# A change to a kernel

A Trainium2 kernel in Tile for eight cores. Each change is traced through the code before it is run; then its result is given, and at the end why.

## The inputs

From the reference program:

~~~python
D_MODEL = 1024
BATCH = 1
SEQ = 512
DEPTH = 1
N_META = 16
BLOCK = 128
N_PAD = BLOCK - N_META
EPS = 1e-6
N_BRANCH = 4
SB_DIM = 64
SB_HEADS = D_MODEL // 128
SB_W = SB_HEADS * SB_DIM
RET_QK = 64
RET_V = 128
RET_HEADS = D_MODEL // 256
RET_QK_W = RET_HEADS * RET_QK
RET_V_W = RET_HEADS * RET_V
RW_DIM = 64
RW_HEADS = D_MODEL // 128
RW_W = RW_HEADS * RW_DIM
RW_W_LORA = 64
RW_A_LORA = 64
RW_V_LORA = 32
RW_G_LORA = 128
RW_IN = 3 * RW_W + RW_W_LORA + RW_A_LORA + RW_G_LORA
RW_LN_EPS = 64e-5
SW_DIM = 64
SW_QH = D_MODEL // 128
SW_KVH = SW_QH // 4
SW_G = SW_QH // SW_KVH
SW_Q_W = SW_QH * SW_DIM
SW_KV_W = SW_KVH * SW_DIM
WINDOW = 128
D_FF = 4 * D_MODEL
IN_SIZES = (SB_W, SB_W, SB_W,
            RET_QK_W, RET_QK_W, RET_V_W, RET_V_W,
            RW_IN,
            SW_Q_W, SW_KV_W, SW_KV_W,
            N_BRANCH * D_MODEL)
N_IN = 3 * SB_W + 2 * RET_QK_W + 2 * RET_V_W + RW_IN + SW_Q_W + 2 * SW_KV_W + N_BRANCH * D_MODEL
~~~

The reference program's inputs, by name, type and shape, before any split over the cores:

~~~text
x: bfloat16 [1, 512, 1024]
meta: bfloat16 [16, 1024]
norm1_g: bfloat16 [1, 1024]
w_in: bfloat16 [1, 1024, 9728]
rw_mu: bfloat16 [1, 1792]
rw_w0: bfloat16 [1, 512]
rw_w2: bfloat16 [1, 64, 512]
rw_a0: bfloat16 [1, 512]
rw_a2: bfloat16 [1, 64, 512]
rw_g2: bfloat16 [1, 128, 512]
rw_kk: bfloat16 [1, 512]
rw_ka: bfloat16 [1, 512]
rw_rk: bfloat16 [1, 8, 64]
rw_ln_g: bfloat16 [1, 512]
rw_ln_b: bfloat16 [1, 512]
rw_v0: bfloat16 [0, 512]
rw_v1: bfloat16 [0, 1024, 32]
rw_v2: bfloat16 [0, 32, 512]
sw_qn_g: bfloat16 [1, 64]
sw_kn_g: bfloat16 [1, 64]
sw_sink: bfloat16 [1, 8]
p_sb: bfloat16 [1, 512, 1024]
p_ret: bfloat16 [1, 512, 1024]
p_rw: bfloat16 [1, 512, 1024]
p_sw: bfloat16 [1, 512, 1024]
w_o: bfloat16 [1, 1024, 1024]
norm2_g: bfloat16 [1, 1024]
w_up: bfloat16 [1, 1024, 4096]
w_down: bfloat16 [1, 4096, 1024]
~~~

## The kernel

This version passes the check below.

~~~python
from contextlib import contextmanager
import numpy as np
import ml_dtypes
import concourse.bass as bass
import concourse.tile as tile
from concourse import mybir
BF = mybir.dt.bfloat16
F32 = mybir.dt.float32
U16 = mybir.dt.uint16
A = mybir.AluOpType
AF = mybir.ActivationFunctionType
AX = mybir.AxisListType
ALL8 = ("core_a", "core_b", "hbm")
GROUPS = [list(range(8))]
C0 = -0.5 * float(np.exp(-0.5))
NEG = -1.0e30
def input_shard_spec():
    last = (None, None, ALL8)
    vec = (None, ALL8)
    return {
        "rw_w0": vec, "rw_a0": vec, "rw_kk": vec, "rw_ka": vec, "rw_ln_g": vec, "rw_ln_b": vec,
        "rw_w2": last, "rw_a2": last, "rw_g2": last, "rw_rk": (None, ALL8, None),
        "sw_sink": vec,
        "p_sb": last, "p_ret": last, "p_rw": last, "p_sw": last,
        "w_up": last, "w_down": last,
    }
def _tables():
    bf = ml_dtypes.bfloat16
    s = np.arange(128)[:, None]
    t = np.arange(128)[None, :]
    ident = np.eye(128, dtype=np.float32)
    strict = (s < t).astype(np.float32)
    incl = (s <= t).astype(np.float32)
    cb = np.concatenate([ident, -strict, incl, strict, incl], axis=1).astype(bf)
    lev = []
    for l in range(7):
        b = 1 << l
        same = (s // (2 * b)) == (t // (2 * b))
        lev.append((same & (s % (2 * b) < b) & (t % (2 * b) >= b)))
    cm = np.zeros((128, 7, 2, 64), np.uint16)
    for l in range(7):
        b = 1 << l
        hi = (np.arange(128) // b) % 2 == 1
        cm[:, l, 0] = lev[l].T[:, ~hi]
        cm[:, l, 1] = lev[l][:, hi]
    cm = cm.reshape(128, -1)
    bias = np.full((8, 128, 288), NEG, np.float32)
    p = np.arange(128)[:, None]
    j = np.arange(128)[None, :]
    for h in range(8):
        sl = 2.0 ** (-8.0 * (h + 1) / 8)
        bias[h, :, 0:128] = np.where(p - j >= 0, -sl * (p - j), NEG)
        bias[h, :, 144:160] = 0.0
        bias[h, :, 160:288] = np.where(p + 128 - j < 128, -sl * (p + 128 - j), NEG)
    tm = np.zeros((128, 2, 129), np.float32)
    tt = np.arange(129)[None, :]
    tm[:, 1] = (s < tt).astype(np.float32) - (s < 64).astype(np.float32)
    tm[:, 0] = tm[:, 1] * (s >= 112)
    dec = np.zeros((8, 2, 528), np.float64)
    i = np.arange(528) - 264
    for c in range(8):
        g = np.log(1.0 - 2.0 ** (-5.0 - (c // 2)))
        dec[c, 0] = np.exp(g * i)
        dec[c, 1] = np.exp(-g * i) * 0.125
    return cb, cm, ident, bias, dec.astype(np.float32), tm.reshape(128, 258)
def build(tc, ins, outs, dbg=None):
    nc = tc.nc
    cb_np, cm_np, id_np, bias_np, dec_np, tm_np = _tables()
    d_cb = nc.inline_tensor(cb_np, name="t_cb")
    d_cm = nc.inline_tensor(cm_np, name="t_cm")
    d_id = nc.inline_tensor(id_np, name="t_id")
    d_bias = nc.inline_tensor(bias_np, name="t_bias")
    d_dec = nc.inline_tensor(dec_np, name="t_dec")
    d_tm = nc.inline_tensor(tm_np, name="t_tm")
    d_cs = nc.inline_tensor(tm_np.sum(0, keepdims=True).astype(ml_dtypes.bfloat16), name="t_cs")
    pid = nc.sync.partition_id()
    with tc.sbuf_pool(name="sb", bufs=1) as P, tc.psum_pool(name="ps", bufs=1) as PP:
        def sb(shape, dt, name, tag=None, bufs=1):
            return P.tile(shape, dt, name=name, tag=tag or name, bufs=bufs)
        cnt = [0]
        def pair(tag="B"):
            return bank(tag=tag + "0"), bank(tag=tag + "1")
        def bank(dt=F32, tag="bank"):
            cnt[0] += 1
            return PP.tile([128, 512] if dt == F32 else [128, 1024], dt, name=f"pk{cnt[0]}", tag=tag, bufs=2 if tag == "bank" else 1)
        turn = [0]
        def any_bank(dt=F32):
            turn[0] += 1
            return bank(dt, ("bank", "mix", "B0", "B1", "bank", "rwk", "A0", "A1")[turn[0] % 8])
        pinned = [False]
        last = [None]
        def behind(ins, prev):
            tc.add_manual_dep(ins.ins, prev.ins.name, mybir.DependencyInfo(mybir.DependencyClass.NoSync, mybir.DependencyReason.DATA), reason="order")
        def pin(ins):
            if pinned[0]:
                if last[0] is not None:
                    behind(ins, last[0])
                last[0] = ins
            return ins
        def mm(out, lhsT, rhs, start=True, stop=True):
            return pin(nc.tensor.matmul(out, lhsT, rhs, start=start, stop=stop))
        def tp(out, in_, idn):
            return pin(nc.tensor.transpose(out, in_, idn))
        @contextmanager
        def later(n=3000):
            was = pinned[0]
            pinned[0] = False
            with tc.high_priority(offset=-n):
                yield
            pinned[0] = was
        dma = nc.sync.dma_start
        onesb = sb([128, 1], BF, "onesb")
        nc.vector.memset(onesb[:], 1.0)
        warm = sb([128, 1], BF, "warm")
        nc.scalar.activation(warm[:], onesb[:], AF.Tanh)
        wz = sb([128, 512], BF, "wz")
        nc.vector.memset(wz[:], 0.0)
        pwz = bank(tag="mix")
        for i in range(18):
            nc.tensor.matmul(pwz[:], wz[:, 0:128], wz[:], start=True, stop=True)
        X = sb([128, 4, 1024], BF, "X")
        FR = sb([128, 4, 1024], BF, "FR")
        XM = sb([128, 1024], BF, "XM")
        nc.vector.memset(XM[:], 0.0)
        xr = ins["x"][0].rearrange("(b p) d -> p b d", p=128)
        g1b = FR[:, 2]
        dma(X[:, 0], xr[:, 0])
        dma(XM[112:128, :], ins["meta"][:, :])
        nc.scalar.dma_start(g1b, ins["norm1_g"][0].partition_broadcast(128))
        dma(X[:, 1], xr[:, 1])
        CB = sb([128, 640], BF, "CB")
        ident = CB[:, 0:128]
        mask4 = CB[:, 128:640]
        nc.scalar.dma_start(ident, d_cb[:, 0:128])
        dma(X[:, 2], xr[:, 2])
        dma(X[:, 3], xr[:, 3])
        wi = ins["w_in"][0].rearrange("(k p) n -> p k n", p=128)
        WZ = sb([128, 8, 640], BF, "WZ")
        WT = sb([128, 8, 512], BF, "WT")
        WG = sb([128, 8, 4, 128], BF, "WG")
        WV2 = sb([128, 8, 64], BF, "WV2")
        def wseg(dst, off):
            dma(dst, wi[:, :, bass.ds(off, dst.shape[-1])])
        PV = sb([128, 16], BF, "PV")
        PL = sb([128, 16], BF, "PL")
        PF = sb([128, 16], F32, "PF")
        nc.vector.memset(PV[:], 0.0)
        nc.vector.memset(PL[:], 0.0)
        mu = ins["rw_mu"][0]
        def pcol(q, t, c, lo, hi, src):
            q(t[lo:hi, c:c + 1], src.unsqueeze(1))
        sd = nc.scalar.dma_start
        gp = nc.gpsimd.dma_start
        W2X = sb([65, 64], BF, "W2X")
        A2X = sb([128, 64], BF, "A2X")
        pcol(gp, PV, 1, 0, 128, mu[1536:1664])
        pcol(gp, PV, 4, 0, 64, ins["rw_a0"][0])
        pcol(gp, PV, 5, 0, 64, ins["rw_kk"][0])
        pcol(gp, PV, 6, 0, 64, ins["rw_ka"][0])
        sd(W2X[0:64, :], ins["rw_w2"][0])
        sd(W2X[64:65, :], ins["rw_w0"][:, :])
        sd(A2X[64:128, :], ins["rw_a2"][0])
        dma(WZ[:, :, 128:384], wi[:, :, 4608:4864])
        pcol(dma, PV, 0, 0, 64, mu[bass.ds(pid * 64, 64)])
        pcol(dma, PV, 0, 64, 128, mu[bass.ds(pid * 64 + 512, 64)])
        wseg(WZ[:, :, 0:64], pid * 64 + 3072)
        wseg(WZ[:, :, 64:128], pid * 64 + 3584)
        TM = sb([128, 2, 129], F32, "TM")
        dma(TM[:], d_tm[:, :].rearrange("p (a t) -> p a t", a=2))
        CSX = sb([65, 2, 129], BF, "CSX")
        dma(CSX[64:65], d_cs[:, :].rearrange("p (a t) -> p a t", a=2))
        dma(mask4, d_cb[:, 128:640])
        wseg(WT[:, :, 448:512], pid * 64 + 4096)
        BR = sb([128, 6, 64], BF, "BR")
        dma(BR[:, 0], mu[bass.ds(pid * 64 + 1024, 64)].partition_broadcast(128))
        CM = sb([128, 7, 2, 64], U16, "CM")
        dma(CM[:], d_cm[:, :].rearrange("p (l a t) -> p l a t", l=7, a=2))
        wseg(WZ[:, :, 512:576], pid * 64)
        wseg(WZ[:, :, 576:640], pid * 64 + 512)
        wseg(WZ[:, :, 384:448], (pid // 2) * 64 + 1536)
        wseg(WZ[:, :, 448:512], (pid // 2) * 64 + 1792)
        DEC = sb([128, 528], F32, "DEC")
        for q in range(2):
            dma(DEC[64 * q:64 * q + 64, :], d_dec[bass.ds(pid, 1), q, :][0].partition_broadcast(64))
        wseg(WT[:, :, 0:64], pid * 64 + 1024)
        wseg(WT[:, :, 64:128], (pid // 4) * 64 + 5504)
        wseg(WT[:, :, 128:192], pid * 64 + 2048)
        wseg(WT[:, :, 192:256], (pid // 2) * 128 + (1 - pid % 2) * 64 + 2048)
        wseg(WT[:, :, 256:320], pid * 64 + 2560)
        wseg(WT[:, :, 320:384], pid * 64 + 4864)
        wseg(WT[:, :, 384:448], (pid // 4) * 64 + 5376)
        SWB = sb([128, 288], F32, "SWB")
        IDF = sb([128, 128], F32, "IDF")
        dma(IDF[:], d_id[:, :])
        dma(SWB[:], d_bias[bass.ds(pid, 1), :, :][0])
        for b in range(4):
            wseg(WG[:, :, b], pid * 128 + 5632 + 1024 * b)
        PW = sb([128, 2, 8, 128], BF, "PW")
        for p0, j0, n in ((0, 0, "p_sb"), (64, 0, "p_ret"), (64, 1, "p_rw"), (0, 1, "p_sw")):
            dma(PW[p0:p0 + 64, j0], ins[n][0].rearrange("(r p) n -> p r n", p=64))
        XO = sb([64, 1024], BF, "XO")
        dma(XO[:], ins["x"][0, bass.ds(pid * 64, 64), :])
        WU = sb([128, 8, 512], BF, "WU")
        dma(WU[:], ins["w_up"][0].rearrange("(k p) n -> p k n", p=128))
        WD = sb([128, 32, 128], BF, "WD")
        dma(WD[:], ins["w_down"][0].rearrange("(k p) n -> p k n", p=128))
        PM = sb([128, 8], F32, "PM")
        mh = sb([128, 16], F32, "mh")
        nc.gpsimd.memset(mh[:], -0.5)
        hT = sb([128, 8, 641], BF, "hT")
        nc.gpsimd.memset(hT[:, :, 0:113], 0.0)
        th = sb([65, 640], BF, "th")
        nc.gpsimd.memset(th[:], 0.0)
        nc.gpsimd.memset(th[64:65, :], 1.0)
        ssx = sb([128, 5], F32, "ssx")
        junk = FR[:, 3]
        rsx = sb([128, 5], F32, "rsx")
        pinned[0] = True
        hc = {}
        pza = zt_ps = None
        hi_ = {}
        def h_stat(c):
            src = XM[:] if c == 0 else X[:, c - 1]
            nc.scalar.activation(junk, src, AF.Square, accum_out=ssx[:, c:c + 1])
            v = nc.vector.tensor_scalar(out=ssx[:, c:c + 1], in0=ssx[:, c:c + 1], scalar1=1.0 / 1024, scalar2=1e-6, op0=A.mult, op1=A.add)
            if c > 1:
                behind(v, hi_[c - 2])
            return nc.gpsimd.tensor_tensor(out=rsx[:, c:c + 1], in0=ssx[:, c:c + 1], in1=mh[:, 0:1], op=A.pow)
        def h_block(c):
            src = XM[:] if c == 0 else X[:, c - 1]
            H = FR[:, c % 2]
            hi_[c] = nc.vector.scalar_tensor_tensor(out=H, in0=src, scalar=rsx[:, c:c + 1], in1=g1b, op0=A.mult, op1=A.mult)
            pt = bank(BF)
            for k in range(8):
                tp(pt[:, k * 128:(k + 1) * 128], H[:, k * 128:(k + 1) * 128], ident)
            pv = pt[:].rearrange("p (k t) -> p k t", k=8)
            if c == 0:
                behind(nc.vector.tensor_copy(hT[:, :, 113:129], pv[:, :, 112:128]), hi_[0])
            else:
                nc.scalar.copy(hT[:, :, 1 + 128 * c:129 + 128 * c], pv)
        def z_block(ps, col, c):
            main, meta = ps
            o = meta[:, 0:16] if c == 0 else main[:, 128 * c - 128:128 * c]
            lo, hi = (113, 129) if c == 0 else (128 * c + 1, 128 * c + 129)
            for k in range(8):
                mm(o, WZ[:, k, col:col + 128], hT[:, k, lo:hi], start=(k == 0), stop=(k == 7))
        pwa = pair("A")
        prk = pair("B")
        h_stat(0)
        for c in range(5):
            if c < 4:
                lastpow = h_stat(c + 1)
            h_block(c)
            if c > 0:
                z_block(pwa, 128, c - 1)
                z_block(prk, 0, c - 1)
        lasth = hi_[4]
        z_block(pwa, 128, 4)
        z_block(prk, 0, 4)
        with tc.issue_after(lastpow.ins):
            pcol(gp, PL, 0, 0, 128, mu[1664:1792])
            pcol(gp, PL, 1, 0, 64, ins["rw_rk"][0, 0])
            gp(BR[:, 1], ins["rw_ln_g"][0].partition_broadcast(128))
            gp(BR[:, 2], ins["rw_ln_b"][0].partition_broadcast(128))
            gp(BR[:, 3], ins["sw_qn_g"][0].partition_broadcast(128))
            gp(BR[:, 4], ins["sw_kn_g"][0].partition_broadcast(128))
            gp(BR[:, 5, 0:1], ins["sw_sink"][0].partition_broadcast(128))
            G2 = sb([128, 64], BF, "G2")
            gp(G2[:], ins["rw_g2"][0])
            N2 = sb([128, 8], BF, "N2")
            gp(N2[:], ins["norm2_g"][0].rearrange("(k p) -> p k", p=128))
            onesf = sb([128, 528], F32, "onesf")
            nc.gpsimd.memset(onesf[:], 1.0)
            KR = sb([64, 5, 2, 128], BF, "KR")
            BK = sb([64, 5, 2, 128], BF, "BK")
            sqk = sb([64, 640], BF, "sqk")
            rkp = sb([64, 640], BF, "rkp")
            for tt in (KR, BK):
                nc.gpsimd.memset(tt[:, 0, :, 0:112], 0.0)
            nc.gpsimd.memset(sqk[:, 0:112], 0.0)
            nc.gpsimd.memset(rkp[:, 0:112], 0.0)
            T = sb([128, 5, 128], BF, "T")
            TT = sb([128, 5, 128], BF, "TT")
            XS = sb([128, 5, 128], BF, "XS")
            nc.gpsimd.memset(XS[:], 0.0)
            for tt in (T, TT):
                nc.gpsimd.tensor_copy(tt[:], ident.unsqueeze(1).to_broadcast([128, 5, 128]))
        def shift_mix(ps, m, m1, out):
            main, meta = ps
            t = sb([128, 528], F32, f"smt{cnt[0]}", "smt", 2)
            nc.scalar.activation(t[:, 0:16], meta[:, 0:16], AF.Identity, scale=m1)
            nc.scalar.activation(t[:, 16:528], main[:], AF.Identity, scale=m1)
            nc.vector.tensor_copy(out[:, 0:1], t[:, 0:1])
            nc.vector.scalar_tensor_tensor(out=out[:, 1:17], in0=meta[:, 0:16], scalar=m, in1=t[:, 1:17], op0=A.mult, op1=A.add)
            nc.vector.scalar_tensor_tensor(out=out[:, 17:528], in0=main[:, 0:511], scalar=m, in1=t[:, 17:528], op0=A.mult, op1=A.add)
        with tc.issue_after(lasth.ins):
            nc.vector.tensor_copy(PF[:], PV[:])
            nc.vector.tensor_scalar(out=PM[:, 0:3], in0=PF[:, 0:3], scalar1=-1.0, scalar2=1.0, op0=A.mult, op1=A.add)
            nc.vector.tensor_scalar(out=PM[:, 3:5], in0=PF[:, 3:5], scalar1=0.5, scalar2=None, op0=A.mult)
            nc.vector.tensor_scalar(out=PM[:, 5:6], in0=PF[:, 6:7], scalar1=0.5, scalar2=None, op0=A.mult)
            nc.vector.tensor_scalar(out=PM[:, 6:7], in0=PF[:, 6:7], scalar1=-0.5, scalar2=1.0, op0=A.mult, op1=A.add)
            wv2f = sb([128, 64], BF, "wv2f")
            WV1 = sb([128, 8, 64], BF, "WV1")
            nc.vector.tensor_scalar(out=wv2f[:], in0=BR[:, 0], scalar1=-1.0, scalar2=1.0, op0=A.mult, op1=A.add)
            nc.vector.tensor_tensor(out=WV2[:], in0=WT[:, :, 448:512], in1=BR[:, 0].unsqueeze(1).to_broadcast([128, 8, 64]), op=A.mult)
            nc.vector.tensor_tensor(out=WV1[:], in0=WT[:, :, 448:512], in1=wv2f[:].unsqueeze(1).to_broadcast([128, 8, 64]), op=A.mult)
        VR = sb([128, 5, 64], BF, "VR")
        V4 = sb([128, 5, 256], BF, "V4")
        QK = sb([128, 5, 128], F32, "QK")
        sbg = sb([128, 4, 64], BF, "sbg")
        tbg = sb([128, 4, 64], F32, "tbg")
        GT = sb([128, 4, 512], BF, "GT")
        YT = sb([128, 2, 512], BF, "YT")
        YP = ((0, 0), (64, 0), (64, 1), (0, 1))
        def flip(src, bidx, tag="mix"):
            pt = bank(BF, tag)
            for i in range(4):
                tp(pt[0:64, i * 128:i * 128 + 128], src[:, i], ident)
            p0, j0 = YP[bidx]
            nc.scalar.copy(YT[p0:p0 + 64, j0], pt[0:64, 0:512])
        def rv():
            pv_ = bank()
            for c in range(5):
                for k in range(8):
                    mm(pv_[:, c * 64:c * 64 + 64], hT[:, k, 1 + c * 128:129 + c * 128], WV1[:, k], start=(k == 0), stop=False)
                    if k % 4 == 3:
                        yield
                for k in range(8):
                    mm(pv_[:, c * 64:c * 64 + 64], hT[:, k, c * 128:128 + c * 128], WV2[:, k], start=False, stop=(k == 7))
                    if k % 4 == 3:
                        yield
            nc.scalar.copy(VR[:], pv_[:, 0:320].rearrange("p (c e) -> p c e", c=5))
        def zt(ps, col):
            for k in range(8):
                mm(ps[:], WZ[:, k, col:col + 128], hT[:, k, 129:641], start=(k == 0), stop=(k == 7))
                yield
        def zmeta(o, col):
            for k in range(8):
                mm(o, WZ[:, k, col:col + 128], hT[:, k, 113:129], start=(k == 0), stop=(k == 7))
        def tok(c):
            pw = bank()
            for k in range(8):
                mm(pw[:, 0:448], hT[:, k, 1 + c * 128:129 + c * 128], WT[:, k, 0:448], start=(k == 0), stop=(k == 7))
                yield
            nc.scalar.copy(V4[:, c], pw[:, 0:256])
            nc.scalar.copy(QK[:, c], pw[:, 320:448])
            if c > 0:
                nc.scalar.activation(tbg[:, c - 1], pw[:, 256:320], AF.Tanh, scale=0.5)
                nc.vector.scalar_tensor_tensor(out=sbg[:, c - 1], in0=tbg[:, c - 1], scalar=1.0, in1=pw[:, 256:320], op0=A.add, op1=A.mult)
        def gate(b):
            pz = bank()
            for k in range(8):
                mm(pz[:], WG[:, k, b], hT[:, k, 129:641], start=(k == 0), stop=(k == 7))
                yield
            nc.scalar.activation(GT[:, b], pz[:], AF.Tanh, scale=0.5)
        cgd = sb([128, 528], BF, "cgd")
        sg = sb([128, 528], BF, "sg")
        PLF = sb([128, 4], F32, "PLF")
        lg = sb([128, 4, 64], F32, "lg")
        qb = sb([128, 4, 64], F32, "qb")
        zg = sb([128, 528], BF, "zg")
        def rw_gate():
            ps = bank()
            yield from zt(ps, 256)
            nc.scalar.copy(zg[:, 16:528], ps[:])
            behind(nc.vector.tensor_copy(PLF[:, 0:1], PL[:, 0:1]), mark[0])
            behind(nc.vector.tensor_scalar(out=PLF[:, 1:2], in0=PL[:, 0:1], scalar1=-1.0, scalar2=1.0, op0=A.mult, op1=A.add), mark[0])
            nc.vector.tensor_scalar(out=cgd[:], in0=zg[:], scalar1=PLF[:, 1:2], scalar2=None, op0=A.mult)
            nc.vector.scalar_tensor_tensor(out=cgd[:, 1:528], in0=zg[:, 0:527], scalar=PLF[:, 0:1], in1=cgd[:, 1:528], op0=A.mult, op1=A.add)
            nc.scalar.activation(cgd[:], cgd[:], AF.Tanh, scale=0.5)
            nc.gpsimd.tensor_scalar(out=sg[:], in0=cgd[:], scalar1=0.5, scalar2=0.5, op0=A.mult, op1=A.add)
            nc.gpsimd.tensor_tensor(out=rkp[:, 112:640], in0=cr, in1=kp[:], op=A.mult)
        def rw_bonus(tag):
            pgt = bank(tag=tag)
            for i in range(4):
                mm(pgt[:, i * 64:i * 64 + 64], sg[:, 16 + i * 128:144 + i * 128], G2[:])
            for c in range(1, 5):
                mm(pgt[:, 256 + c:257 + c], rkp[:, c * 128:(c + 1) * 128], PL[0:64, 1:2])
            bon = sb([128, 4], F32, "bon")
            nc.vector.tensor_copy(bon[:], pgt[:, 257:261])
            pgv = pgt[:, 0:256].rearrange("p (c e) -> p c e", c=4)
            for i in range(4):
                nc.vector.scalar_tensor_tensor(out=qb[:, i], in0=VR[:, i + 1], scalar=bon[:, i:i + 1], in1=BR[:, 2], op0=A.mult, op1=A.add)
            nc.vector.tensor_tensor(out=lg[:], in0=pgv, in1=BR[:, 1].unsqueeze(1).to_broadcast([128, 4, 64]), op=A.mult)
            nc.vector.tensor_tensor(out=qb[:], in0=pgv, in1=qb[:], op=A.mult)
        qT = sb([64, 640], BF, "sbq")
        kT = sb([64, 640], BF, "sbk")
        SBT = sb([128, 2, 1281], F32, "SBT")
        Am = [sb([128, 640], BF, f"sba{i}") for i in range(4)]
        AT = [sb([128, 640], BF, f"sbt{i}") for i in range(2)]
        def sb_a(i, tag):
            n = 128 * (i + 1)
            m = min(512, 16 + n)
            w, s, a = SBT[:, i % 2, 0:640], SBT[:, i % 2, 640:1281], Am[i]
            nc.gpsimd.memset(a[:, 0:112], 0.0)
            ps = bank(tag=tag)
            q_ = qT[:, 128 + 128 * i:256 + 128 * i]
            mm(ps[:, 0:m], q_, kT[:, 112:112 + m])
            nc.scalar.activation(w[:, 112:112 + m], ps[:, 0:m], AF.Tanh, scale=0.0625)
            if i == 3:
                mm(ps[:, 0:16], q_, kT[:, 624:640])
                nc.scalar.activation(w[:, 624:640], ps[:, 0:16], AF.Tanh, scale=0.0625)
            nc.gpsimd.affine_select(out=w[:, n:128 + n], in_=w[:, n:128 + n], pattern=[[-1, 128]], compare_op=A.is_gt, fill=-1.0, base=0, channel_multiplier=1)
            nc.gpsimd.tensor_scalar(out=w[:, 112:128 + n], in0=w[:, 112:128 + n], scalar1=-0.5, scalar2=0.5, op0=A.mult, op1=A.add)
            nc.gpsimd.memset(s[:, 128 + n:129 + n], 1.0)
            hi, init = 128 + n, 1.0
            for lo in ((112 + n) // 2, 112) if i > 1 else (112,):
                nc.vector.tensor_tensor_scan(out=s[:, hi - 1:lo - 1:-1], data0=w[:, hi - 1:lo - 1:-1], data1=onesf[:, 0:hi - lo], initial=init, op0=A.mult, op1=A.mult)
                hi, init = lo, s[:, lo:lo + 1]
            nc.gpsimd.tensor_tensor(out=a[:, 112:128 + n], in0=s[:, 113:129 + n], in1=s[:, 112:128 + n], op=A.subtract)
        def sb_b(i, tag):
            n = 128 * (i + 1)
            a, at = Am[i], AT[i % 2]
            pt = bank(BF, tag)
            for j in range(i + 2):
                tp(pt[:, j * 128:j * 128 + 128], a[:, j * 128:j * 128 + 128], ident)
            nc.scalar.copy(at[:, 0:128 + n], pt[:, 0:128 + n])
        def sb_v(i, tag):
            at = AT[i % 2]
            po = bank(tag=tag)
            for j in range(i + 2):
                mm(po[0:64, 0:128], V4[:, j, 0:64], at[:, j * 128:j * 128 + 128], start=(j == 0), stop=(j == i + 1))
            nc.scalar.copy(YT[0:64, 0, i * 128:i * 128 + 128], po[0:64, 0:128])
        rqk = sb([128, 528], BF, "rqk")
        rkk = sb([64, 528], BF, "rkk")
        RP = sb([128, 5, 512], BF, "RP")
        kpad = sb([64, 128], BF, "kpad")
        ssr = sb([128, 4], F32, "ssr")
        jk2 = sb([128, 128], BF, "jk2")
        YRE = sb([128, 4, 64], BF, "YRE")
        def ret_a(c, tag):
            if c == 0:
                nc.gpsimd.memset(RP[:, 0], 0.0)
                nc.gpsimd.memset(kpad[:], 0.0)
                nc.gpsimd.tensor_copy(kpad[:, 112:128], rkk[:, 0:16])
            if True:
                q0 = max(c - 1, 0) * 128
                pp_ = bank(tag=tag)
                lhs = kpad[:] if c == 0 else rkk[:, 16 + (c - 1) * 128:16 + c * 128]
                mm(pp_[:, q0:512], lhs, rqk[0:64, 16 + q0:528])
                if c == 0:
                    nc.scalar.copy(RP[:, 0], pp_[:])
                else:
                    nc.vector.tensor_tensor(out=RP[:, c, q0:q0 + 128], in0=pp_[:, q0:q0 + 128], in1=mask4[:, 128:256], op=A.mult)
                    if c < 4:
                        nc.scalar.copy(RP[:, c, q0 + 128:512], pp_[:, q0 + 128:512])
        def ret_b(tag):
            pro = bank(tag=tag)
            for i in range(4):
                for c in range(i + 2):
                    mm(pro[:, i * 128:i * 128 + 128], RP[:, c, i * 128:i * 128 + 128], V4[:, c, 128:256], start=(c == 0), stop=(c == i + 1))
            for i in range(4):
                nc.scalar.activation(jk2[:], pro[:, i * 128:i * 128 + 128], AF.Square, accum_out=ssr[:, i:i + 1])
            nc.vector.tensor_scalar(out=ssr[:], in0=ssr[:], scalar1=4.0 / 128, scalar2=4e-6, op0=A.mult, op1=A.add)
            nc.gpsimd.tensor_tensor(out=ssr[:], in0=ssr[:], in1=mh[:, 0:4], op=A.pow)
            for i in range(4):
                nc.vector.scalar_tensor_tensor(out=YRE[:, i], in0=pro[:, i * 128:i * 128 + 64], scalar=ssr[:, i:i + 1], in1=sbg[:, i], op0=A.mult, op1=A.mult)
        ssq = sb([128, 10], F32, "ssq")
        rqk10 = sb([128, 10], F32, "rqk10")
        gqk = sb([128, 64], F32, "gqk")
        jk3 = sb([128, 64], BF, "jk3")
        sq_ = sb([64, 640], F32, "swq")
        sk_ = sb([64, 640], F32, "swk")
        sm = sb([128, 4, 4], F32, "sm")
        sink32 = sb([128, 1], F32, "sink32")
        L = [sb([128, 288], F32, f"swl{i}") for i in range(4)]
        PN = [sb([128, 288], BF, f"swp{i}") for i in range(4)]
        PT = [sb([128, 384], BF, f"swt{i}") for i in range(2)]
        YSW = sb([128, 4, 64], BF, "YSW")
        def sw_prep(c):
            if c == 0:
                nc.scalar.copy(VM[:], V4[96:128, 0, 64:128])
                nc.gpsimd.tensor_copy(sink32[:], BR[:, 5, 0:1])
                nc.gpsimd.tensor_tensor(out=gqk[:], in0=BR[:, 3], in1=BR[:, 4], op=A.mult)
                nc.gpsimd.tensor_scalar(out=gqk[:], in0=gqk[:], scalar1=0.125, scalar2=None, op0=A.mult)
            cc_ = slice(2 * c, 2 * c + 2)
            for a_ in range(2):
                nc.scalar.activation(jk3[:], QK[:, c, 64 * a_:64 * a_ + 64], AF.Square, accum_out=ssq[:, 2 * c + a_:2 * c + a_ + 1])
            nc.gpsimd.tensor_scalar(out=ssq[:, cc_], in0=ssq[:, cc_], scalar1=1.0 / 64, scalar2=1e-6, op0=A.mult, op1=A.add)
            nc.gpsimd.tensor_tensor(out=rqk10[:, cc_], in0=ssq[:, cc_], in1=mh[:, 0:2], op=A.pow)
            nc.vector.scalar_tensor_tensor(out=QK[:, c, 64:128], in0=QK[:, c, 64:128], scalar=rqk10[:, 2 * c + 1:2 * c + 2], in1=gqk[:], op0=A.mult, op1=A.mult)
        def sw_flip(c, tag):
            pt = bank(tag=tag)
            tp(pt[:, 0:128], QK[:, c], IDF[:])
            cs = slice(128 * c, 128 * c + 128)
            nc.vector.tensor_copy(sk_[:, cs], pt[64:128, 0:128])
            if c:
                nc.scalar.copy(sq_[:, cs], pt[0:64, 0:128])
        VM = sb([32, 64], BF, "VM")
        def sw_blocks(i):
            yield 0, 128, slice(128 * (i + 1), 128 * (i + 2)), V4[:, i + 1, 64:128]
            yield 128, 32, slice(96, 128), VM[:]
            if i:
                yield 160, 128, slice(128 * i, 128 * (i + 1)), V4[:, i, 64:128]
        def sw_logits(i, tag):
            blocks = list(sw_blocks(i))
            n = 288 if i else 160
            l = L[i]
            ps = bank(tag=tag)
            for o, w, ks, v_ in blocks:
                mm(ps[:, o:o + w], sq_[:, 128 * (i + 1):128 * (i + 2)], sk_[:, ks])
            nc.vector.scalar_tensor_tensor(out=l[:, 0:n], in0=ps[:, 0:n], scalar=rqk10[:, 2 * i + 2:2 * i + 3], in1=SWB[:, 0:n], op0=A.mult, op1=A.add)
            nc.vector.tensor_reduce(out=sm[:, 0, i:i + 1], in_=l[:, 0:n], axis=AX.X, op=A.max)
            nc.vector.tensor_scalar(out=sm[:, 1, i:i + 1], in0=sm[:, 0, i:i + 1], scalar1=sink32[:], scalar2=-1.0, op0=A.max, op1=A.mult)
            nc.scalar.activation(PN[i][:, 0:n], l[:, 0:n], AF.Exp, bias=sm[:, 1, i:i + 1], accum_out=sm[:, 2, i:i + 1])
            nc.scalar.activation(sm[:, 3, i:i + 1], sm[:, 1, i:i + 1], AF.Exp, bias=sink32[:])
        def sw_out(i, tag):
            nc.vector.tensor_tensor(out=sm[:, 2, i:i + 1], in0=sm[:, 2, i:i + 1], in1=sm[:, 3, i:i + 1], op=A.add)
            nc.vector.reciprocal(sm[:, 2, i:i + 1], sm[:, 2, i:i + 1])
            blocks = list(sw_blocks(i))
            n = 288 if i else 160
            pt = bank(BF, tag)
            for j, (o, w, ks, v_) in enumerate(blocks):
                tp(pt[0:w, j * 128:j * 128 + 128], PN[i][:, o:o + w], ident)
            p_ = PT[i % 2]
            nc.scalar.copy(p_[:, 0:128], pt[:, 0:128])
            nc.scalar.copy(p_[0:32, 128:256], pt[0:32, 128:256])
            if i:
                nc.scalar.copy(p_[:, 256:384], pt[:, 256:384])
        def sw_v(i, tag):
            p_ = PT[i % 2]
            pso = bank(tag=tag)
            blocks = list(sw_blocks(i))
            for j, (o, w, ks, v_) in enumerate(blocks):
                mm(pso[:, 0:64], p_[0:w, j * 128:j * 128 + 128], v_, start=(j == 0), stop=(j == len(blocks) - 1))
            mark[0] = nc.vector.tensor_scalar(out=YSW[:, i], in0=pso[:, 0:64], scalar1=sm[:, 2, i:i + 1], scalar2=None, op0=A.mult)
        steps = {}
        issued = {}
        free_at = {}
        vt = [17.0]
        dt = [0.42]
        tags = ["B0", "B1", "mix"]
        stop = [False]
        def step(name, fn, deps, evac=0.8, cost=0.2, tag=True):
            steps[name] = (fn, deps, evac, cost, tag)
        def try_step(force=False):
            for name, (fn, deps, evac, cost, tag) in steps.items():
                if name in issued or any(d not in issued for d, _ in deps):
                    continue
                if not force and any(vt[0] < issued[d] + l for d, l in deps):
                    continue
                t = None
                if tag:
                    t = min(tags, key=lambda x: free_at.get(x, 0.0))
                    if not force and vt[0] < free_at.get(t, 0.0):
                        continue
                with tc.high_priority(offset=-LB):
                    fn(t) if tag else fn()
                vt[0] += cost
                if tag:
                    free_at[t] = vt[0] + evac
                issued[name] = vt[0]
                return True
            return False
        def fill(n):
            for _ in range(n):
                if next(F, "end") == "end":
                    break
                vt[0] += dt[0]
                try_step()
        def done(name):
            issued[name] = vt[0]
        step("rg", rw_bonus, [("gd", 5.0)], 2.2, 0.3)
        for c in range(5):
            step(f"swf{c}", lambda t, c=c: sw_flip(c, t), [(f"tok{c}", 2.8)], 1.2, 0.25)
        for i in range(4):
            step(f"swl{i}", lambda t, i=i: sw_logits(i, t), [("swf0", 1.0), (f"swf{i}", 1.0), (f"swf{i + 1}", 1.0)], 1.0, 0.6)
            step(f"swt{i}", lambda t, i=i: sw_out(i, t), [(f"swl{i}", 3.0)], 1.0, 0.2)
            step(f"swv{i}", lambda t, i=i: sw_v(i, t), [(f"swt{i}", 1.2), (f"tok{i + 1}", 1.0)], 0.6, 0.1)
        for i in range(4):
            step(f"sba{i}", lambda t, i=i: sb_a(i, t), [("zsb", 1.2)] + ([(f"sba{i - 2}", 3.0)] if i > 1 else []), 1.0, 0.3)
        for i in range(4):
            step(f"sbt{i}", lambda t, i=i: sb_b(i, t), [(f"sba{i}", 6.0)], 0.9, 0.3)
            step(f"sbv{i}", lambda t, i=i: sb_v(i, t), [(f"sbt{i}", 1.2), (f"tok{i + 1}", 1.0)], 0.6, 0.2)
        for c in range(5):
            step(f"ra{c}", lambda t, c=c: ret_a(c, t), [("zret", 1.8)], 1.0, 0.25)
        step("rb", ret_b, [("ra4", 1.2), ("tok4", 1.2)], 4.0, 0.8)
        def filler():
            yield from rv()
            ps = bank()
            yield from zt(ps, 512)
            nc.scalar.copy(qT[:, 128:640], ps[0:64, :])
            nc.scalar.copy(kT[:, 128:640], ps[64:128, :])
            pm = bank(tag="B1")
            for j, col in enumerate((512, 256, 384)):
                zmeta(pm[:, 16 * j:16 * j + 16], col)
                yield
            nc.scalar.copy(kT[:, 112:128], pm[64:128, 0:16])
            nc.scalar.copy(zg[:, 0:16], pm[:, 16:32])
            nc.vector.tensor_tensor(out=rqk[:, 0:16], in0=pm[:, 32:48], in1=DEC[:, 0:16], op=A.mult)
            free_at["B1"] = vt[0] + 1.5
            done("zsb")
            for c in range(5):
                yield from tok(c)
                with tc.high_priority(offset=-LB):
                    sw_prep(c)
                done(f"tok{c}")
                if c == GDP:
                    yield from rw_gate()
                    done("gd")
            ps = bank()
            yield from zt(ps, 384)
            nc.vector.tensor_tensor(out=rqk[:, 16:528], in0=ps[:], in1=DEC[:, 16:528], op=A.mult)
            nc.vector.tensor_copy(rkk[:], rqk[64:128, :])
            done("zret")
            for b in (2, 1, 0, 3):
                yield from gate(b)
                done(f"g{b}")
        GDP = 2
        LB = 0
        F = filler()
        FI = (2, 3)
        mark = [lasth]
        cwa = sb([128, 528], BF, "cwa")
        shift_mix(pwa, PF[:, 1:2], PM[:, 1:2], cwa)
        nc.scalar.activation(th[0:64, 112:640], cwa[0:64, :], AF.Tanh)
        fill(12)
        pw0 = bank(tag="rwk")
        for c in range(5):
            mm(pw0[:, c * 64:c * 64 + 64], th[:, c * 128:c * 128 + 128], W2X[:])
        ts1 = sb([128, 5, 64], F32, "ts1")
        tsf = ts1[:].rearrange("p c e -> p (c e)")
        nc.scalar.activation(tsf, pw0[:, 0:320], AF.Tanh, scale=0.5)
        crk = sb([128, 528], BF, "crk")
        shift_mix(prk, PF[:, 0:1], PM[:, 0:1], crk)
        ck = sb([64, 528], BF, "ck")
        ckk = sb([64, 528], BF, "ckk")
        cr = crk[0:64, :]
        nc.vector.tensor_copy(ck[:], crk[64:128, :])
        nc.vector.tensor_scalar(out=ckk[:], in0=ck[:], scalar1=PF[0:64, 5:6], scalar2=None, op0=A.mult)
        ta = sb([64, 528], BF, "ta")
        ps, pm = pair()
        mm(pm[0:64, 0:16], A2X[64:128, :], cwa[64:128, 0:16])
        mm(ps[0:64, :], A2X[64:128, :], cwa[64:128, 16:528])
        nc.scalar.activation(ta[:, 0:16], pm[0:64, 0:16], AF.Tanh, bias=PM[0:64, 4:5], scale=0.5)
        nc.scalar.activation(ta[:, 16:528], ps[0:64, :], AF.Tanh, bias=PM[0:64, 4:5], scale=0.5)
        fill(4)
        E = sb([64, 6, 129], BF, "E")
        Ei = sb([64, 6, 129], BF, "Ei")
        pD = pair("A")
        for c in range(5):
            o = pD[c // 3][0:64, (c % 3) * 129:(c % 3) * 129 + 129]
            mm(o, th[64:65, 0:64], CSX[64:65, min(c, 1)], start=True, stop=False)
            mm(o, ts1[:, c], TM[:, min(c, 1)], start=False, stop=True)
        for g, n in ((0, 3), (1, 2)):
            for ee, sc in ((E, C0), (Ei, -C0)):
                nc.scalar.activation(ee[:, 3 * g:3 * g + n].rearrange("p c t -> p (c t)"), pD[g][0:64, 0:n * 129], AF.Exp, scale=sc)
        Fc = sb([64, 4], F32, "Fc")
        kka = sb([64, 528], BF, "kka")
        mk = sb([64, 528], BF, "mk")
        kp = sb([64, 528], BF, "kp")
        nc.gpsimd.tensor_tensor(out=sqk[:, 112:640], in0=ckk[:], in1=ckk[:], op=A.mult)
        nc.vector.tensor_scalar(out=mk[:], in0=ta[:], scalar1=PM[0:64, 5:6], scalar2=PM[0:64, 6:7], op0=A.mult, op1=A.add)
        nc.vector.tensor_tensor(out=kp[:], in0=ck[:], in1=mk[:], op=A.mult)
        nc.vector.scalar_tensor_tensor(out=kka[:], in0=ta[:], scalar=1.0, in1=ckk[:], op0=A.add, op1=A.mult)
        fill(8)
        pn = bank(tag="rwk")
        for c in range(5):
            mm(pn[:, c:c + 1], sqk[:, c * 128:(c + 1) * 128], onesb[0:64, :])
        n2 = sb([128, 5], F32, "n2")
        nc.vector.tensor_scalar(out=n2[:], in0=pn[:, 0:5], scalar1=1e-24, scalar2=2.0, op0=A.max, op1=A.mult)
        nc.vector.reciprocal(n2[:], n2[:])
        def segs(dst, src, j, e, sh):
            yield dst[:, 0, j, 112:128], src[:, 0:16], e[:, 0, 112 + sh:128 + sh]
            for c in (1, 3):
                yield dst[:, c:c + 2, j, :], src[:, c * 128 - 112:c * 128 + 144].rearrange("p (c t) -> p c t", c=2), e[:, c:c + 2, sh:128 + sh]
        plan = [list(segs(KR, ckk, 0, E, 0)), list(segs(BK, kka, 0, Ei, 1)), list(segs(KR, cr, 1, E, 1)), list(segs(BK, kp, 1, Ei, 1))]
        for gi in (1, 0, 2):
            for pl in plan:
                o, a, e = pl[gi]
                mark[0] = nc.vector.tensor_tensor(out=o, in0=a, in1=e, op=A.mult)
        fill(3)
        QS = sb([128, 5, 512], BF, "QS")
        QR = sb([128, 5, 256], BF, "QR")
        for c, tag in ((1, "A0"), (2, "A1"), (0, "rwk"), (3, "A0"), (4, "A1")):
            pq = bank(tag=tag)
            fill(1)
            rhs = KR[:, c].rearrange("p a t -> p (a t)")
            mm(pq[:, 0:256], BK[:, c, 0], rhs)
            mm(pq[:, 256:512], BK[:, c, 1], rhs)
            nc.vector.scalar_tensor_tensor(out=QS[:, c, 0:256], in0=pq[:, 0:256], scalar=n2[:, c:c + 1], in1=mask4[:, 0:256], op0=A.mult, op1=A.mult)
            nc.scalar.copy(QR[:, c], pq[:, 256:512])
            with later(300):
                nc.gpsimd.tensor_tensor(out=QS[:, c, 256:512], in0=QR[:, c], in1=mask4[:, 256:512], op=A.mult)
        nc.vector.tensor_tensor(out=Fc[:].unsqueeze(2), in0=E[:, 0:4, 128:129], in1=Ei[:, 1:5, 0:1], op=A.mult)
        KT = sb([128, 5, 64], BF, "KTk")
        BT = sb([128, 5, 64], BF, "BTk")
        RH = sb([128, 5, 128], BF, "RH")
        def key_rows():
            ptk = bank(BF)
            for c in range(5):
                tp(ptk[:, c * 192:c * 192 + 64], KR[:, c, 0], ident[0:64, 0:64])
                tp(ptk[:, c * 192 + 64:c * 192 + 128], BK[:, c, 1], ident[0:64, 0:64])
                tp(ptk[:, c * 192 + 128:c * 192 + 192], BK[:, c, 0], ident[0:64, 0:64])
            pv3 = ptk[:, 0:960].rearrange("p (c j e) -> p c j e", c=5, j=3)
            nc.scalar.copy(RH[:, :, 0:64], pv3[:, :, 0])
            nc.scalar.copy(KT[:], pv3[:, :, 1])
            nc.vector.tensor_tensor(out=BT[:], in0=pv3[:, :, 2], in1=n2[:].unsqueeze(2).to_broadcast([128, 5, 64]), op=A.mult)
        def value_rows():
            pbv = bank()
            for c in range(5):
                mm(pbv[:, c * 64:c * 64 + 64], QS[:, c, 256:384], VR[:, c])
            nc.scalar.copy(RH[:, :, 64:128], pbv[:, 0:320].rearrange("p (c e) -> p c e", c=5))
        dt[0] = 0.3
        pinv = pair("A")
        pit = bank(tag="rwk")
        for lv in range(7):
            b = 1 << lv
            def half(ap, hi):
                return ap.rearrange("p c (n two b) -> p c n two b", two=2, b=b)[:, :, :, hi]
            def cols(ap):
                return ap.rearrange("p (c n b) -> p c n b", n=64 // b, b=b)
            g_ = []
            for gi, cs in enumerate(((0, 1, 2), (3, 4))):
                n = len(cs)
                c0, c1 = cs[0], cs[-1] + 1
                px = pinv[gi][:, 0:64 * n]
                pyt = pit[:, 192 * gi:192 * gi + 64 * n]
                th_, tth, xsh = half(T[:, c0:c1], 0), half(TT[:, c0:c1], 1), half(XS[:, c0:c1], 0)
                g_.append((cs, px, pyt, th_, tth, xsh))
                for i, c in enumerate(cs):
                    mm(px[:, i * 64:i * 64 + 64], QS[:, c, 0:128], th_[:, i])
                nc.scalar.copy(xsh, cols(px))
            fill(FI[0])
            if lv == 1:
                key_rows()
            if lv == 4:
                value_rows()
            for cs, px, pyt, th_, tth, xsh in g_:
                for i, c in enumerate(cs):
                    mm(px[:, i * 64:i * 64 + 64], TT[:, c], xsh[:, i])
                for i, c in enumerate(cs):
                    mm(pyt[:, i * 64:i * 64 + 64], XS[:, c], tth[:, i])
            for k in range(2):
                for cs, px, pyt, th_, tth, xsh in g_:
                    mk_ = CM[:, lv, k].rearrange("p (n b) -> p n b", b=b).unsqueeze(1).to_broadcast([128, len(cs), 64 // b, b])
                    mark[0] = nc.vector.copy_predicated((th_, tth)[k], mk_, cols((px, pyt)[k]))
            fill(FI[1])
        dt[0] = 0.5
        UN = sb([128, 5, 128], BF, "UN")
        pu = pair("A")
        for c in range(5):
            mm(pu[c // 4][:, (c % 4) * 128:(c % 4) * 128 + 128], TT[:, c], RH[:, c])
        nc.scalar.activation(UN[:, 0:4], pu[0][:].rearrange("p (c e) -> p c e", c=4), AF.Identity, scale=-1.0)
        nc.scalar.activation(UN[:, 4], pu[1][:, 0:128], AF.Identity, scale=-1.0)
        fill(3)
        RTP = sb([64, 4, 128], BF, "RTP")
        PHT = sb([64, 3, 64], BF, "PHT")
        GS = sb([64, 4, 64], BF, "GS")
        pph = bank(tag="rwk")
        for i in range(3):
            c = i + 1
            mm(pph[0:64, i * 64:i * 64 + 64], UN[:, c, 0:64], BT[:, c])
        nc.vector.tensor_tensor(out=PHT[:], in0=pph[0:64, 0:192].rearrange("p (c e) -> p c e", c=3), in1=ident[0:64, 0:64].unsqueeze(1).to_broadcast([64, 3, 64]), op=A.add)
        pr = bank(tag="A0")
        def state(c):
            o = bank(tag="A1" if c % 2 == 0 else "rwk")[0:64, 0:64]
            if c > 0:
                mm(o, PHT[:, c - 1], GS[:, c - 1], start=True, stop=False)
            mm(o, KT[:, c], VR[:, c], start=(c == 0), stop=False)
            mm(o, BT[:, c], UN[:, c, 64:128], start=False, stop=True)
            nc.vector.tensor_scalar(out=GS[:, c], in0=o, scalar1=Fc[:, c:c + 1], scalar2=None, op0=A.mult)
        state(0)
        for i in range(4):
            c = i + 1
            mm(pr[0:64, i * 128:i * 128 + 128], UN[:, c, 0:64], QS[:, c, 128:256], start=True, stop=False)
            mm(pr[0:64, i * 128:i * 128 + 128], ident[0:64, 0:64], KR[:, c, 1], start=False, stop=True)
        nc.scalar.copy(RTP[:], pr[0:64, 0:512].rearrange("p (c e) -> p c e", c=4))
        for c in range(1, 4):
            state(c)
            fill(2)
        YRW = sb([128, 4, 64], BF, "YRW")
        yn = sb([128, 4, 64], F32, "yn")
        bst = sb([128, 4, 6], F32, "bst")
        bag = sb([128, 4, 2], F32, "bag")
        py = bank(tag="rwk")
        for i in range(4):
            c = i + 1
            ysl = py[:, i * 64:i * 64 + 64]
            mm(ysl, RTP[:, i], GS[:, i], start=True, stop=False)
            mm(ysl, QS[:, c, 384:512], VR[:, c], start=False, stop=False)
            mm(ysl, QS[:, c, 128:256], UN[:, c, 64:128], start=False, stop=True)
        rst = sb([128, 4], F32, "rst")
        for i in range(4):
            nc.vector.bn_stats(bst[:, i], py[:, i * 64:i * 64 + 64])
        for i in range(4):
            nc.vector.bn_aggr(bag[:, i], bst[:, i])
        nc.vector.tensor_scalar(out=rst[:].unsqueeze(2), in0=bag[:, :, 1:2], scalar1=64e-5, scalar2=None, op0=A.add)
        nc.gpsimd.tensor_tensor(out=rst[:], in0=rst[:], in1=mh[:, 0:4], op=A.pow)
        fill(12)
        YG = [sb([128, 8, 512], BF, "YG0", "X"), sb([128, 8, 512], BF, "YG1", "WT")]
        acc = sb([128, 512], BF, "acc")
        gm = sb([128, 512], BF, "gm")
        mT = sb([128, 512], BF, "mT")
        def gather(cc, q, dst, src, pat="R p f -> S p R f"):
            r = cc.sems[q]
            cc.wait_inc(r, cc.remote_dma_broadcast_einops(dst, src, remote_sem=r, repeat=pat), acquire=[dst])
        def a2a(cc, q, dst, src):
            r = cc.sems[q]
            cc.wait_inc(r, cc.remote_dma_broadcast_einops(dst, src, remote_sem=r, rearrange="R p S f -> S p R f"), acquire=[dst])
        merged = []
        def gate_in(b, pp_):
            dst = acc if b == 2 else gm
            nc.vector.scalar_tensor_tensor(out=dst[:], in0=GT[:, b], scalar=1.0, in1=pp_[:], op0=A.add, op1=A.mult)
            merged.append(b)
            if b != 2:
                o = mT if len(merged) == 4 else acc
                nc.vector.tensor_tensor(out=o[:], in0=acc[:], in1=gm[:], op=A.add)
        def merge(b, tag):
            p0, j0 = YP[b]
            pp_ = bank(tag=tag)
            for r in range(8):
                mm(pp_[:], PW[p0:p0 + 64, j0, r], YG[j0][p0:p0 + 64, r], start=(r == 0), stop=(r == 7))
            gate_in(b, pp_)
        with tc.collective(replica_groups=GROUPS, shared_outs=[YG[0][:], YG[1][:]], sems=4) as cy:
            for i in range(4):
                nc.vector.scalar_tensor_tensor(out=yn[:, i], in0=py[:, i * 64:i * 64 + 64], scalar=bag[:, i, 0:1], in1=lg[:, i], op0=A.subtract, op1=A.mult)
            for i in range(4):
                nc.vector.scalar_tensor_tensor(out=YRW[:, i], in0=yn[:, i], scalar=rst[:, i:i + 1], in1=qb[:, i], op0=A.mult, op1=A.add)
            def send(q, b):
                p0, j0 = YP[b]
                gather(cy, q, YG[j0][p0:p0 + 64], YT[p0:p0 + 64, j0])
            def flip_send(src, b, tag):
                flip(src, b, tag)
                send(b, b)
            tags += ["A0", "A1"]
            free_at["A0"] = free_at["A1"] = free_at["rwk"] = vt[0]
            done("rw")
            dt[0] = 0.27
            old = dict(steps)
            steps.clear()
            step("frw", lambda t: flip_send(YRW, 2, t), [("rw", 2.2)], 0.6, 0.3)
            step("fsw", lambda t: flip_send(YSW, 3, t), [("swv3", 0.6)], 0.6, 0.3)
            step("fre", lambda t: flip_send(YRE, 1, t), [("rb", 3.8)], 0.6, 0.3)
            step("fsb", lambda: send(0, 0), [("sbv3", 0.5)], 0, 0, False)
            steps.update(old)
            step("prw", lambda t: merge(2, t), [("frw", 3.6), ("g2", 0)], 0.6, 2.1)
            step("psb", lambda t: merge(0, t), [("fsb", 3.6), ("g0", 0), ("prw", 0)], 0.6, 2.1)
            step("pre", lambda t: merge(1, t), [("fre", 3.6), ("g1", 0), ("prw", 0)], 0.6, 2.1)
            step("psw", lambda t: merge(3, t), [("fsw", 3.6), ("g3", 0), ("prw", 0)], 0.6, 2.1)
            while len([k for k in steps if k not in issued]):
                if try_step():
                    continue
                if next(F, "end") == "end":
                    vt[0] += 0.1
                    if vt[0] > 300:
                        break
                else:
                    vt[0] += dt[0]
            assert all(k in issued for k in steps), [k for k in steps if k not in issued]
        WO = [sb([128, 4, 1024], BF, f"WO{i}", t) for i, t in enumerate(("FR", "WZ"))]
        for i in range(2):
            dma(WO[i][:], ins["w_o"][0].rearrange("(k p) n -> p k n", p=128)[:, 4 * i:4 * i + 4])
        def keep_warm(n):
            pz = any_bank()
            for i in range(n):
                mm(pz[:], wz[:, 0:128], wz[:])
        keep_warm(8)
        MG = sb([128, 8, 64], BF, "MG")
        XX = sb([128, 2, 8, 4, 64], BF, "XX", "SBT")
        with tc.collective(replica_groups=GROUPS, shared_outs=[MG[:], XX[:]], sems=3) as cc:
            a2a(cc, 0, MG[:], mT[:].rearrange("p (s f) -> p s f", s=8))
            N2F = sb([128, 8], F32, "N2F")
            behind(nc.vector.tensor_copy(N2F[:], N2[:]), mark[0])
            for k in range(8):
                behind(nc.vector.tensor_scalar(out=WU[:, k], in0=WU[:, k], scalar1=N2F[:, k:k + 1], scalar2=None, op0=A.mult), mark[0])
            XTO = sb([128, 512], BF, "XTO")
            ptx = any_bank(BF)
            for m in range(8):
                tp(ptx[:, m * 64:m * 64 + 64], XO[:, m * 128:m * 128 + 128], ident[0:64, 0:64])
            nc.scalar.copy(XTO[:], ptx[:, 0:512])
            X2T = sb([128, 512], BF, "X2T")
            for hf in range(2):
                po_ = any_bank()
                for m in range(4):
                    for k in range(8):
                        d0 = (hf * 4 + m) * 128
                        mm(po_[:, m * 64:m * 64 + 64], WO[k // 4][:, k % 4, d0:d0 + 128], MG[:, k], start=(k == 0), stop=(k == 7))
                hs = slice(hf * 256, hf * 256 + 256)
                nc.vector.scalar_tensor_tensor(out=X2T[:, hs], in0=po_[:, 0:256], scalar=0.5, in1=XTO[:, hs], op0=A.mult, op1=A.add)
                gather(cc, 1 + hf, XX[:, hf].rearrange("p r m t -> p r (m t)"), X2T[:, hs])
        U = sb([128, 4, 512], BF, "U", "RP")
        rl = sb([128, 2, 512], BF, "rl", "QS")
        UG = [sb([128, 2, 8, 256], BF, f"UG{j}", t) for j, t in enumerate(("X", "WT", "WG", "hT"))]
        OGt = sb([128, 4, 8, 128], BF, "OGt", "WZ")
        OS = sb([128, 4, 128], BF, "OS")
        with tc.collective(replica_groups=GROUPS, shared_outs=[g[:] for g in UG] + [OGt[:]], sems=12) as cc:
            keep_warm(6)
            for t0 in range(2):
                ts_ = slice(t0 * 256, t0 * 256 + 256)
                for f0 in (0, 2):
                    pus = [any_bank(), any_bank()]
                    for hf, f in ((0, 0), (0, 1), (1, 0), (1, 1)) if f0 == 0 and t0 == 0 else ((0, 0), (1, 0), (0, 1), (1, 1)):
                        for m in range(4):
                            k = hf * 4 + m
                            mm(pus[f][:, 0:256], WU[:, k, (f0 + f) * 128:(f0 + f) * 128 + 128], XX[:, hf, 4 * t0:4 * t0 + 4, m], start=(k == 0), stop=(k == 7))
                        if hf:
                            nc.scalar.activation(rl[:, f, 0:256], pus[f][:, 0:256], AF.Relu)
                            nc.vector.tensor_tensor(out=U[:, f0 + f, ts_], in0=rl[:, f, 0:256], in1=rl[:, f, 0:256], op=A.mult)
                            gather(cc, 4 * t0 + f0 + f, UG[2 * t0 + f0 // 2][:, f], U[:, f0 + f, ts_])
            SQX = sb([128, 2, 4, 512], BF, "SQX", "FR")
            sqv = [SQX[:, hf].rearrange("p m (r t) -> p r m t", r=8) for hf in range(2)]
            nc.scalar.activation(sqv[0], XX[:, 0], AF.Square)
            nc.vector.tensor_tensor(out=sqv[1], in0=XX[:, 1], in1=XX[:, 1], op=A.mult)
            XW = sb([128, 512], BF, "XW")
            dma(XW[:].rearrange("p (a r b t) -> p a r b t", a=1, r=8, b=1), XX[:, bass.ds(pid // 4, 1), :, bass.ds(pid % 4, 1), :])
            r2 = sb([128, 4], F32, "r2")
            x2t = sb([128, 4, 128], F32, "x2t")
            pd = [any_bank() for i in range(4)]
            def down(f, i):
                for r in range(8):
                    mm(pd[i][:, 0:128], UG[2 * (i // 2) + f // 2][:, f % 2, r, (i % 2) * 128:(i % 2) * 128 + 128], WD[:, 4 * r + f], start=(f == 0 and r == 0), stop=(f == 3 and r == 7))
            pss = any_bank()
            for i in range(4):
                for k in range(8):
                    mm(pss[:, i:i + 1], SQX[:, k // 4, k % 4, i * 128:i * 128 + 128], onesb[:], start=(k == 0), stop=(k == 7))
            nc.vector.tensor_scalar(out=r2[:], in0=pss[:, 0:4], scalar1=1.0 / 1024, scalar2=1e-6, op0=A.mult, op1=A.add)
            nc.vector.reciprocal(r2[:], r2[:])
            ptx = any_bank(BF)
            for i in range(4):
                tp(ptx[:, i * 128:i * 128 + 128], XW[:, i * 128:i * 128 + 128], ident)
            nc.scalar.copy(x2t[:].rearrange("p i f -> p (i f)"), ptx[:, 0:512])
            for i in range(4):
                for f in range(4):
                    down(f, i)
                nc.vector.scalar_tensor_tensor(out=OS[:, i], in0=pd[i][:, 0:128], scalar=r2[:, i:i + 1], in1=x2t[:, i], op0=A.mult, op1=A.add)
                gather(cc, 8 + i, OGt[:, i], OS[:, i])
                dma(outs[0][0, i * 128:i * 128 + 128, :].rearrange("p (r f) -> p r f", r=8), OGt[:, i])
        if dbg:
            for nm, t in (("YT", YT), ("mT", mT), ("x2t", x2t), ("T", T), ("QS", QS), ("UN", UN), ("GS", GS), ("VR", VR), ("KR", KR), ("BK", BK), ("hT", hT), ("YRW", YRW), ("X2T", X2T)):
                if nm in dbg:
                    nc.sync.dma_start(dbg[nm], t[:])
def kernel(tc, ins, outs):
    build(tc, ins, outs)
~~~

## The check

Each version is built for the chip and then run in the instruction-level simulator with its race detector on. The run must end, and the outputs must be finite and agree with the reference within bounds. A version can fail by a data race, a semaphore race, a deadlock, NaN or inf, wrong values, a read of memory that it has not written, or a refusal by the build. The simulator fills memory that was never written with NaN and refuses most reads of bytes that still belong to an earlier tile. Tile gives a tile its slot at its first write; tiles of one tag take their slots in the order in which the code first writes them, while other ready work may be reordered; a deadlock over slots is found when the kernel is built.

## Change 1, to the kernel above

~~~diff
--- before.py
+++ after.py
@@ -537,7 +537,7 @@
             for name, (fn, deps, evac, cost, tag) in steps.items():
                 if name in issued or any(d not in issued for d, _ in deps):
                     continue
-                if not force and any(vt[0] < issued[d] + l for d, l in deps):
+                if not force and any(vt[0] < issued[d] + l * (2.0 if dt[0] > 0.28 else 1.0) for d, l in deps):
                     continue
                 t = None
                 if tag:
@@ -590,6 +590,8 @@
             nc.vector.tensor_tensor(out=rqk[:, 0:16], in0=pm[:, 32:48], in1=DEC[:, 0:16], op=A.mult)
             free_at["B1"] = vt[0] + 1.5
             done("zsb")
+            yield from rw_gate()
+            done("gd")
             for c in range(5):
                 yield from tok(c)
                 with tc.high_priority(offset=-LB):
@@ -606,10 +608,10 @@
             for b in (2, 1, 0, 3):
                 yield from gate(b)
                 done(f"g{b}")
-        GDP = 2
-        LB = 0
+        GDP = -1
+        LB = 1000
         F = filler()
-        FI = (2, 3)
+        FI = (3, 4)
         mark = [lasth]
         cwa = sb([128, 528], BF, "cwa")
         shift_mix(pwa, PF[:, 1:2], PM[:, 1:2], cwa)
~~~

### Trace

1. Hunks in order.
 - `try_step` multiplies each latency `l` by 2.0 while `dt[0] > 0.28`. This moves the issue points of all steps and their banks on `B0`, `B1` and `mix`.
 - `filler` runs `rw_gate()` and `done("gd")` right after `zsb`. This touches one `bank` slot and `zg`, `cgd`, `sg`, `PLF`, `rkp`.
 - `GDP = -1` removes the old call after `tok(2)`.
 - `LB = 1000` lowers the priority of steps and `sw_prep`.
 - `FI = (3, 4)` gives seven filler trips per inversion level instead of five.

2. Do the operands of the moved `rw_gate` exist? `rv` yields 20 times, `zt(ps, 512)` 8 and the meta loop 3, so `rw_gate` starts at trip 32. Before the QS loop, 12+4+8+3 = 27 trips have run; the loop adds five, so trip 32 falls at its last turn. The tail, which reads `cr` and `kp`, runs at trip 40, inside level 1. `crk` and `kp` were written before the `fill(8)`. `zg[:, 0:16]` is copied at trip 32, and `zg[:, 16:528]` just before `cgd` is formed. Every read has an earlier writer.

3. Can `behind(..., mark[0])` form a cycle? At trip 40 `mark[0]` is the last `copy_predicated` of level 0, already emitted on the same engine. The edge points backward in program order.

4. Do the two `bank` slots suffice? `rw_gate` opens one at trip 32 and its only reader, `nc.scalar.copy(zg[:, 16:528], ps[:])`, comes at trip 40. `key_rows` runs after trips 40-42 of level 1, when only `tok(0)`'s bank is open. `value_rows` likewise meets one open tok bank. No third tile has to wait for a reader that is emitted later.

5. `yn` reads `lg` and `YRW` reads `qb` at the top of the collective, outside any step. Is `rg` issued before that? Take t = 0 at `zsb`. Trip 32 adds 0.42 and later trips 0.3. `sba0` needs 2.4 and goes at trip 39 (stamp 2.82), where `gd` is stamped at trip 40. `rg` needs 12.82 and is first in the dictionary; with step costs it goes near trip 69. The last trip before the collective is 27+5+49+21 = 102. `rw_bonus` therefore writes `lg` and `qb` first.

6. Can `AT[i % 2]` be overwritten before `sb_v` reads it? `sbv0` does not gate `sbt2`, so the order rests on times. `tok0` is stamped 5.52 and `tok1` 7.92; `sba2` goes near 9.1 and `sba3` near 9.7. `sbt0` (ready 14.82) goes near trip 74 at 15.3 and `sbt1` one trip later. `sbv0` (ready 17.7) goes near trip 79 and `sbv1` near 80. `sbt2` needs 21.1 and goes near trip 84; `sbt3` follows. Both readers come first, and before the multiplier falls back to 1.

7. The same question for `PT[i % 2]`. `swf0` goes near 11.5, `swf1` 13.8, `swl0` 16.8, `swt0` 23.1 and `swv0` 26.3 (trip 90). `swf3` goes near 20.8, so `swl2` near 24.2, and `swt2` is not ready before 30.2. `swt1` goes near 27 and `swv1` near 29.4 or slightly later, while `swl3` near 28 holds `swt3` to about 34. Readers keep ahead of the overwrites.

8. Of the `ra` steps `rb` names only `ra4`, yet reads all of `RP`. All five `ra` steps become ready together at `zret` plus 3.6, and dictionary order issues `ra0` to `ra3` first.

9. Does the filler end early, or a step remain? It has 31+8+40+8+32 = 119 yields against 102 trips, so gates finish in the final loop, where `dt[0] = 0.27` makes the factor 1. `g2` is still stamped before `prw`, and `vt` stays far below 300, so the assert closes it.

10. Can `LB = 1000` reorder something harmful? Matmuls remain chained by `pin`; other engines follow tracked accesses. Slots of one tag follow code order, and the added edges also run forward. The sends are lowered too, but the second collective's `mT` exchange depends on `gate_in`, which needs the merges. How the collective's ready signals are ordered under a lowered priority is not printed.

11. No fault was found. The riskiest new access is the overwrite of `AT[0]` by `sbt2`, closed by the `sbv0` entry issuing about five trips earlier. The expectation is a pass, with some residue on the lowered sends.

Verdict before the run: it passes the check (chance of passing: 84 in 100).

### Result

The version passed the check.

## Why change 1 passed

A near version read memory that it had not written, or went out of bounds:

~~~text
concourse.bass_interp.WorkerFailure: Worker process crashed during simulation: 1 (exit code 1), 2 (exit code 1), 3 (exit code 1), 4 (exit code 1), 5 (exit code 1), 6 (exit code 1), 7 (exit code 1), 8 (exit code 1)
Worker 1 raised RuntimeError: Attempt to read data for sbuf tensor lg_416 (id: 61) accessed memory that's uninitialized
(The other workers' errors are in this exception's `raised`, and on stderr.)
~~~

From that version to this one:

~~~diff
--- before.py
+++ after.py
@@ -538,5 +538,5 @@
                 if name in issued or any(d not in issued for d, _ in deps):
                     continue
-                if not force and any(vt[0] < issued[d] + l * (2.5 if dt[0] > 0.28 else 1.0) for d, l in deps):
+                if not force and any(vt[0] < issued[d] + l * (2.0 if dt[0] > 0.28 else 1.0) for d, l in deps):
                     continue
                 t = None
@@ -591,4 +591,6 @@
             free_at["B1"] = vt[0] + 1.5
             done("zsb")
+            yield from rw_gate()
+            done("gd")
             for c in range(5):
                 yield from tok(c)
@@ -607,8 +609,8 @@
                 yield from gate(b)
                 done(f"g{b}")
-        GDP = 2
+        GDP = -1
         LB = 1000
         F = filler()
-        FI = (1, 2)
+        FI = (3, 4)
         mark = [lasth]
         cwa = sb([128, 528], BF, "cwa")
~~~

The weakest place is `lg` and `qb`. They are written by `rw_bonus`, a scheduled step, but read by fixed code at the top of the first collective (`in1=lg[:, i]`). No entry in `steps` ties that reader to `rg`; by the code, `rg` must be issued within the filler trips before it.

In this version `rw_gate` follows `done("zsb")`, so `done("gd")` falls at trip 40. `step("rg", rw_bonus, [("gd", 5.0)], 2.2, 0.3)` times 2.0 asks for 10.0. At 0.3 a trip, without step costs, that is met by trip 73; with them, near trip 69. `FI = (3, 4)` gives 102 trips before the collective.

The near version had `GDP = 2` and `FI = (1, 2)`: `gd` falls at trip 64, and only 12+4+8+3+5+21+3+6+12 = 74 trips precede the reader. Trips 64 to 74 add 11 × 0.5 = 5.5 plus step costs, against 5.0 × 2.5 = 12.5. So `rg` was still unissued, and the message names the result: `sbuf tensor lg_416` is uninitialized. Which of the three differences would suffice alone is not run. `LB = 1000` stands in both, so it is not what separates them.

In the starting kernel `gd` also falls at trip 64, but 88 trips and an unscaled 5.0 protected `lg`.

On a chip. No chip run of this version is shown, and a pass in the simulator leaves that open.

The trace in hindsight. The forecast was right. Step 5 decided it: it asked whether `rg` precedes the fixed reads of `lg` and `qb`, and its figures recount correctly (`gd` at trip 40, stamp 2.82, due at 12.82, near trip 69 of 102). The near version failed on exactly that read. The `AT` and `PT` schedules of steps 6 and 7 also recount to within a trip: `sbt0` trip 74, `sbv0` 79, `sbt2` 84 or 85, `swv0` 90 or 91. The spread comes from `sba2`, which falls due at trip 58 on an exact tie that floating-point rounding decides; the order of readers and overwrites is the same either way. Step 11 nonetheless called the `AT[0]` overwrite the riskiest access, while the near run points to `lg`. Step 10 left the ready signals open under lowered priority; the pass settles that for this version in the simulator only.

To carry over. When a change alters latency factors, filler counts or the trip at which a dependency is stamped, recount the trips to each fixed reader outside the step table, and check that the step writing its operand is issued before it.
